# A change to a kernel

A Trainium2 kernel in raw Bass. Each change is traced through the code before it is run; then its result is given, and at the end why.

## The inputs

From the reference program:

~~~python
D_MODEL = 1024
BATCH = 1
SEQ = 1024
DEPTH = 2
DEC_BATCH = 1
DEC_SEQ = 32
PAST_LEN = 512
CHUNK = 64
Q_BLOCK = 128
D_HEAD = 64
H_A = (D_MODEL // 2) // D_HEAD
B_WIDTH = D_MODEL // 2
G_B = 4
B_CHUNK = 128
H_C = (D_MODEL // 2) // D_HEAD
KV_C = max(1, H_C // 4)
H_IDX = 4
D_IDX = 64
TOPK_MAX = 256
D_D = D_MODEL // 2
CONV_W = 3
D_FF = 4 * D_MODEL
N_EVEN = (DEPTH + 1) // 2
N_ODD = DEPTH // 2
EPS = 1e-6
NEG = -1e30
EVEN_SPLITS = (H_A * D_HEAD, H_A * D_HEAD, H_A * D_HEAD, B_WIDTH, B_WIDTH)
ODD_SPLITS = (H_C * D_HEAD, KV_C * D_HEAD, KV_C * D_HEAD, H_IDX * D_IDX, D_IDX, H_IDX, D_D, D_D, D_D)
EVEN_IN = sum(EVEN_SPLITS)
ODD_IN = sum(ODD_SPLITS)
MIX_OUT = H_A * D_HEAD + B_WIDTH
kernel_name = 'hybrid_streaming_encoder_step'
_drawn_inputs = setup_inputs
def setup_inputs(seed: int = 0) -> dict:
    key = jax.random.key(seed)
    ks = iter(jax.random.split(key, 32))
    def nrm(shape, scale=1.0):
        return jax.random.normal(next(ks), shape, jnp.float32) * scale
    def gain(shape):
        return 1.0 + 0.05 * nrm(shape)
    return {
        'x_prompt': nrm((BATCH, SEQ, D_MODEL)),
        'x_sample': nrm((DEC_BATCH, DEC_SEQ, D_MODEL)),
        'cache_a_k': nrm((N_EVEN, DEC_BATCH, PAST_LEN, H_A, D_HEAD)),
        'cache_a_v': nrm((N_EVEN, DEC_BATCH, PAST_LEN, H_A, D_HEAD)),
        'cache_c_k': nrm((N_ODD, DEC_BATCH, PAST_LEN, KV_C, D_HEAD)),
        'cache_c_v': nrm((N_ODD, DEC_BATCH, PAST_LEN, KV_C, D_HEAD)),
        'cache_c_kidx': nrm((N_ODD, DEC_BATCH, PAST_LEN, D_IDX)),
        'state_d_conv': nrm((N_ODD, DEC_BATCH, CONV_W - 1, D_D)),
        'norm_mix_g': gain((DEPTH, D_MODEL)),
        'norm_ffn_g': gain((DEPTH, D_MODEL)),
        'w_in_even': nrm((N_EVEN, D_MODEL, EVEN_IN), D_MODEL ** -0.5),
        'gq_a': gain((N_EVEN, D_HEAD)),
        'gk_a': gain((N_EVEN, D_HEAD)),
        'g_b': gain((N_EVEN, B_WIDTH)),
        'ws_b': nrm((N_EVEN, G_B, B_CHUNK, B_CHUNK), B_CHUNK ** -0.5),
        'bs_b': gain((N_EVEN, G_B, B_CHUNK)),
        'w_out_even': nrm((N_EVEN, MIX_OUT, D_MODEL), MIX_OUT ** -0.5),
        'w_in_odd': nrm((N_ODD, D_MODEL, ODD_IN), D_MODEL ** -0.5),
        'gq_c': gain((N_ODD, D_HEAD)),
        'gk_c': gain((N_ODD, D_HEAD)),
        'conv_w_d': nrm((N_ODD, CONV_W, D_D), CONV_W ** -0.5),
        'w_out_odd': nrm((N_ODD, MIX_OUT, D_MODEL), MIX_OUT ** -0.5),
        'w_ffn1': nrm((DEPTH, D_MODEL, D_FF), D_MODEL ** -0.5),
        'w_ffn2': nrm((DEPTH, D_FF, D_MODEL), D_FF ** -0.5),
    }
def setup_inputs(seed=0):
    import zlib
    import numpy as np
    out = dict(_drawn_inputs(seed))
    spreads = {}
    factors = {'gq_a': 4.208, 'gq_c': 8.0}
    for name, (base, spread) in spreads.items():
        noise = np.random.default_rng([zlib.crc32(name.encode()), seed]).standard_normal(out[name].shape)
        drawn = base * np.exp(spread * noise) if base else spread * noise
        out[name] = __import__('jax').numpy.asarray(drawn.astype(out[name].dtype))
    for name, factor in factors.items():
        out[name] = (out[name] * factor).astype(out[name].dtype)
    return out
~~~

## The kernel

This version passes the check below. Parts that the changes do not touch are left out, as marked.

~~~python
from contextlib import ExitStack
import concourse.bass as bass
from concourse import mybir
F32 = mybir.dt.float32
F32R = mybir.dt.float32r
BF16 = mybir.dt.bfloat16
I32 = mybir.dt.int32
ALU = mybir.AluOpType
ACT = mybir.ActivationFunctionType
P = 128
D = 1024
KT = D // P
TP, TS = 1024, 32
# ... lines 14 to 19 left out
HD = 64
# ... lines 21 to 26 left out
QC = 512
# ... lines 28 to 55 left out
def build_encoder(nc, dram):
    ctx = ExitStack()
    with ctx:
# ... lines 59 to 80 left out
        xtok = at("xtok", o_h, [P, NTT, D])
        rstd = at("rstd", o_e, [P, NT])
        ident = at("ident", o_f, [P, P])
# ... lines 84 to 99 left out
        abuf = at("abuf", o_h + 18432, [P, 9, QC])
        abuf2 = at("abuf2", o_h + 61440, [P, 3, QC])
        spr = at("spr", o_h + 18432, [P, 4, 2, QC], F32R)
        pair = [at(f"pair{i}", o, [P, 2, QC]) for i, o in enumerate((o_e + 13952, o_z + 20 * ZB, o_e + 5760))]
        zs = [abuf2[:, 0, :], abuf2[:, 1, :], abuf2[:, 2, :], abuf[:, 8, :], pair[0][:, 0, :], pair[0][:, 1, :]]
# ... lines 105 to 207 left out
        def pe_ffn(pe, u0, j0, blkh, c0, times):
# ... lines 209 to 217 left out
            def chunk(c, first_up=True, du=0, dj2=0, dh=0):
# ... lines 219 to 224 left out
                for m in range(KT):
                    gemm_tile(pe, j + m, u % 2, 2, m * P, D, P, lambda k, b: hid[:, c % 2, k, b, :], dj2)
# ... lines 227 to 231 left out
        def act_ffn(act, ch, j0, c0, times):
            for i, (b, c, n) in enumerate(((6, 0, 512), (7, 512, 512), (6, TP, TS))):
                act.wait_ge(ss_done, 3 * (times - 1) + i + 1)
                act.activation(rstd[:, c:c + n], PS[:, b, 0:n], ACT.Sqrt, bias=eps[:, 0:1],
                               scale=1.0 / D).then_inc(rt_done, 1)
# ... lines 237 to 314 left out
        xsq = at("xsq", o_z + 10 * ZB, [P, NTT, D])
        diag = at("diag", o_z + 19 * ZB, [P, NTT, P])
        def act_x_sums(act):
# ... lines 318 to 324 left out
            act.activation(xss[:, 1, :], xss[:, 0, :], ACT.Sqrt, bias=eps[:, 0:1], scale=1.0 / D).then_inc(xss_done, 1)
        def dve_x_diag(dve, ch):
            dve.wait_ge(xss_done, NTT + 1)
            ch.link(dve.reciprocal(xss[:, 0, :], xss[:, 1, :]))
            for i in range(NTT):
                dve.tensor_scalar(diag[:, i, :], ident[:, :], xss[:, 0, i:i + 1], None, ALU.mult).then_inc(xd_done, 1)
# ... lines 331 to 336 left out
        def act_norm(act, n):
# ... lines 338 to 343 left out
            else:
# ... lines 345 to 349 left out
                act.activation(tri3(rstd[:, :]), psz(j), ACT.Sqrt, bias=eps[:, 0:1],
                               scale=1.0 / D).then_inc(set_free[j % 2], 1)
# ... lines 352 to 458 left out
        def pe_turn(pe, bank, s, i):
            c0, m = tok(i)
            for t in range(4):
                mm = pe.transpose(PS[0:m, bank, t * P:(t + 1) * P], Z[:, s + t, c0:c0 + m], ident[:, :])
# ... lines 463 to 504 left out
        def pe_ws(pe):
            pe.wait_ge(ws_in, 32)
            pe.wait_ge(vb_read, NTT)
            for g in range(4):
                mm = pe.transpose(PS[:, 6, g * P:(g + 1) * P], wsb[:, g, :], ident[:, :])
# ... lines 510 to 626 left out
        a_z = sem("a_z")
        a_c = sem("a_c")
        a_q = sem("a_q")
        a_zc = sem("a_zc")
# ... lines 631 to 635 left out
        a_s = sem("a_s")
        a_t = sem("a_t")
# ... lines 638 to 640 left out
        def span(s):
            p, qc, kt, e = STEPS[s]
            return max(0, kt * P - qc * QC)
# ... lines 644 to 649 left out
        def pe_stick(pe):
# ... lines 651 to 653 left out
            for it in range(NS + 4):
                if it < NS:
                    p, qc, kt, e = STEPS[it]
                    if it >= 4:
                        pe.wait_ge(a_zc, it - 3)
                    if it % 24 == 0:
                        pe.wait_ge(a_q, 2 * p + 2)
                    c0 = span(it)
                    z = PS[:, it % 4, :]
                    mm = pe.matmul(z[:, c0:QC], Z[:, EK + p, kt * P:(kt + 1) * P],
                                   qpa[:, p % 2, e, qc * QC + c0:(qc + 1) * QC],
                                   start=True, stop=True, skip_group_check=True)
                    if kt >= 4 * qc:
                        mm = pe.matmul(z[:, c0:c0 + P], ident_r[:, :], dneg_r[:, :], start=False, stop=True,
                                       skip_group_check=True)
                    mm.then_inc(a_z, 1)
                s = it - 3
                if 0 <= s < NS:
                    p, qc, kt, e = STEPS[s]
                    pe.wait_ge(a_lo, s + 1)
                    if s >= 2:
                        pe.wait_ge(a_t, s - 1)
                    c0 = span(s)
                    for i in range(2):
                        mm = pe.matmul(PS[:, 4 + e, c0:QC], tri_r[:, :], spr[:, s % 4, i, c0:QC],
                                       start=(first(s) and i == 0), stop=True, skip_group_check=True)
                    mm.then_inc(a_s, 1)
                s = it - 4
                if 0 <= s < NS:
                    p, qc, kt, e = STEPS[s]
                    g = group_of(s)
                    c0 = span(s)
                    pe.wait_ge(a_w, s + 1)
                    if first(s) and g >= 2:
                        pe.wait_ge(a_o, g - 1)
                    if not last(s):
                        for i in range(2):
                            pe.matmul(PS[:, 4 + e, c0:QC], ctri_r[:, :], spr[:, s % 4, i, c0:QC], start=False,
                                      stop=True, skip_group_check=True)
                    h0 = (2 * p + e) * HD
                    pe.matmul(PS[64 * e:64 * e + 64, 6 + g % 2, c0:QC], vtok[:, kt, h0:h0 + HD],
                              zs[s % 6][:, c0:QC], start=first(s), stop=last(s),
                              skip_group_check=True).then_inc(a_pv, 1)
        def dve_stick(dve, ch):
            for x, y in ((tri_r, tri), (ctri_r, ctri), (ident_r, ident), (dneg_r, dneg)):
                dve.tensor_copy(x[:, :], y[:, :]).then_inc(a_c, 1)
            for it in range(NS + 4):
# ... lines 701 to 707 stand in the diff
                    dve.wait_ge(a_zc, it + 1)
                    if it >= 4:
                        dve.wait_ge(a_lo, it - 3)
                    dve.tensor_scalar(sp[it % 4][:, c0:QC], z, SPMAX, None, ALU.min).then_inc(a_min, 1)
                s = it - 1
                if 0 <= s < NS:
                    c0 = span(s)
                    dve.wait_ge(a_l, s + 1)
                    x = sp[s % 4][:, c0:QC]
                    dve.tensor_tensor(x, zs[s % 6][:, c0:QC], x, ALU.max).then_inc(a_sp, 1)
                s = it - 3
                if 0 <= s < NS:
                    c0 = span(s)
                    dve.wait_ge(a_s, s + 1)
                    z = zs[s % 6][:, c0:QC]
                    dve.scalar_tensor_tensor(z, PS[:, 4 + STEPS[s][3], c0:QC], -1.0, z,
                                             ALU.mult, ALU.add).then_inc(a_t, 1)
                s = it - 4
                if 0 <= s < NS and last(s) and STEPS[s][3] == 1:
                    p, qc, kt, e = STEPS[s]
                    g = group_of(s)
                    dve.wait_ge(a_pv, s + 1)
                    dve.tensor_copy(Z[:, EQ + p, qc * QC:(qc + 1) * QC], PS[:, 6 + g % 2, :]).then_inc(a_o, 1)
        def act_stick(act, ch):
            for it in range(NS + 4):
                if it < NS:
                    c0 = span(it)
                    act.wait_ge(a_min, it + 1)
                    x = sp[it % 4][:, c0:QC]
                    ch.link(act.activation(x, x, ACT.Exp))
                    act.activation(x, x, ACT.Ln, bias=1.0).then_inc(a_l, 1)
                s = it - 3
                if 0 <= s < NS:
                    c0 = span(s)
                    act.wait_ge(a_t, s + 1)
                    x = zs[s % 6][:, c0:QC]
                    act.activation(x, x, ACT.Exp).then_inc(a_w, 1)
                s = it - 1
                if 0 <= s < NS:
                    c0 = span(s)
                    act.wait_ge(a_sp, s + 1)
                    if s >= 4:
                        act.wait_ge(a_pv, s - 3)
                    act.activation(spr[:, s % 4, 0, c0:QC], sp[s % 4][:, c0:QC], ACT.Copy).then_inc(a_hi, 1)
        def pool_stick(pool):
            def queries(p):
                for e in range(2):
                    pool.tensor_scalar(qpa[:, p % 2, e, 0:TP], Z[:, EQ + p, 0:TP], heads[:, e:e + 1],
                                       HD * HD ** -0.5, ALU.mult, ALU.mult).then_inc(a_q, 1)
# ... lines 757 to 762 left out
            for s in range(NS):
# ... lines 764 to 768 left out
                pool.tensor_tensor(spr[:, s % 4, 1, c0:QC], sp[s % 4][:, c0:QC],
                                   spr[:, s % 4, 0, c0:QC].bitcast(F32), ALU.subtract).then_inc(a_lo, 1)
# ... lines 771 to 787 left out
        def pe_sample_stick(pe):
            pe.wait_ge(b_in, 32)
            pe.wait_ge(a_o, 8)
            for t in range(4):
                for i in range(PT):
                    mm = pe.transpose(PS[:, t, i * P:(i + 1) * P], kpt[:, i, t * P:(t + 1) * P], ident[:, :])
# ... lines 794 to 815 left out
            for hh in range(NH):
                e, p = hh % 2, hh // 2
                for kt in range(5):
                    m = P if kt < 4 else TS
                    v = vpt[:, kt, hh * HD:(hh + 1) * HD] if kt < 4 else vtok[0:TS, 8, hh * HD:(hh + 1) * HD]
                    mm = pe.matmul(PS[64 * e:64 * e + 64, 7, p * TS:(p + 1) * TS], v,
                                   sw[0:m, kt, e * P + p * TS:e * P + (p + 1) * TS], start=(kt == 0), stop=(kt == 4))
            mm.then_inc(b_pv, 1)
        def dve_sample_stick(dve, ch):
            for t in range(4):
                dve.wait_ge(b_kt, t + 1)
                dve.tensor_copy(kpT[:, t, :], PS[:, t, :]).then_inc(b_kr, 1)
            for kt in range(5):
                n = P if kt < 4 else TS
                dve.wait_ge(b_z, kt + 1)
                b0 = 4 + 2 * (kt % 2)
                ch.link(dve.tensor_scalar(sz[0:n, kt, :].rearrange("p (e c) -> p e c", e=2),
                                          PS[0:n, b0:b0 + 2, 0:P], HD ** -0.5, None, ALU.mult))
                if kt == 4:
                    x = sz[0:TS, kt, :].rearrange("p (h q) -> p h q", h=NH)
                    ch.link(dve.tensor_tensor(x, x, dneg[0:TS, 0:TS].unsqueeze(1).to_broadcast([TS, NH, TS]), ALU.add))
                dve.scalar_tensor_tensor(sl[0:n, kt, :], sz[0:n, kt, :], -1.0, sz[0:n, kt, :], ALU.mult,
                                         ALU.min).then_inc(b_na, 1)
            dve.wait_ge(out_k, 32)
            for kt in range(5):
                n = P if kt < 4 else TS
                dve.wait_ge(b_l, kt + 1)
                dve.scalar_tensor_tensor(ssp[0:n, kt, :], sz[0:n, kt, :], 0.0, sl[0:n, kt, :],
                                         ALU.max, ALU.add).then_inc(b_sp, 1)
            for kt in range(5):
                n = P if kt < 4 else TS
                dve.wait_ge(b_s, kt + 1)
                dve.scalar_tensor_tensor(sw[0:n, kt, :], PS[0:n, kt, 0:SW], -1.0, sz[0:n, kt, :],
                                         ALU.mult, ALU.add).then_inc(b_t, 1)
            dve.wait_ge(b_pv, 1)
            dve.tensor_copy(Z[:, EQ:EQ + 4, TP:NT],
                            PS[:, 7, 0:P].rearrange("p (t q) -> p t q", t=4)).then_inc(att_a, 1)
        def act_sample_stick(act, ch):
            for kt in range(5):
                n = P if kt < 4 else TS
                act.wait_ge(b_na, kt + 1)
                x = sl[0:n, kt, :]
                ch.link(act.activation(x, x, ACT.Exp))
                act.activation(x, x, ACT.Ln, bias=1.0).then_inc(b_l, 1)
            for kt in range(5):
                n = P if kt < 4 else TS
# ... lines 862 to 868 stand in the diff
        vptc = r2("vptc", 37888, [P, PT, P])
        kptc = r2("kptc", 39936, [P, 2, PT, P])
        m01 = r2("m01", 44032, [P, 2, 256])
        sel = Z[:, 6:9, 0:D]
        cinp = r2("cinp", 46080, [P, 4, NT + 4])
        st = r2("st", 63040, [P, 4, 72])
        yc = at("yc", o_z + OC * ZB, [P, NT + 2])
        ytap = at("ytap", o_z + (OC + 2) * ZB, [P, NT + 2])
        zslot = lambda name, s, shape: at(name, o_z + s * ZB, shape)
        rl = [zslot("rl0", 9, [P, D]), zslot("rl1", 10, [P, D])]
        qiP = zslot("qiP", 16, [P, 4, NT])
        kiD = zslot("kiD", 11, [P, NT])
        kipT = zslot("kipT", 12, [P, PAST])
        kitok = zslot("kitok", 13, [P, NTT, HD])
        kipt = zslot("kipt", 14, [P, PT, P])
        kic = zslot("kic", 15, [P, NTT, 68])
        reach = at("reach", o_z + 6 * ZB, [P, SC_S + PAST + TS], BF16)
        pT = [at(f"pT{i}", o, [P, D]) for i, o in enumerate((o_z + 6 * ZB, o_z + 6 * ZB + 4096,
                                                             o_z + OH * ZB, o_z + OH * ZB + 4096))]
        kS = Z[:, 8, :]
        kip_in, kid_in = sem("kip_in"), sem("kid_in")
        i_tp, i_rd = sem("i_tp"), sem("i_rd")
        i_mm, i_relu, i_acc = sem("i_mm"), sem("i_relu"), sem("i_acc")
        ki_out, out_c = sem("ki_out"), sem("out_c")
        sel_done = sem("sel_done")
        sel_free = sem("sel_free")
        spread4o = zslot("spread4o", 8, [P, 4, P])
        O_SQ = [8, 19, 20, 8, 19]
        cand_set, act_count = sem("cand_set"), sem("act_count")
        c_tp, c_rd = sem("c_tp"), [sem("c_rd_dve"), sem("c_rd_act")]
        ks_in, cp_in, cst_in = sem("ks_in"), sem("cp_in"), sem("cst_in")
        cv_done, y_done = sem("cv_done"), sem("y_done")
        c_l, c_m, c_e, c_t, c_pv = (sem(x) for x in ("c_logits", "c_max", "c_exp", "c_turned", "c_pv"))
        c_pt = [sem("c_pt_act"), sem("c_pt_dve")]
        c_r, c_n, c_at = sem("c_recip"), sem("c_norm"), sem("c_at")
        NPAIR = 36
        ROWS = [P] * 6 + [TS]
        SC0 = [SCORE0[b] for b in range(2, 8)] + [SC_S]
        SCN = [P * (b + 1) for b in range(2, 8)] + [PAST + TS]
        ACT_BLOCKS, DVE_BLOCKS = (5, 4, 3), (2, 1, 6, 0)
        def banks(b, n, m):
            return PS[0:m, b:b + 2, :].rearrange("p b n -> p (b n)")[:, 0:n]
        def act_z_evac(act, j0, s0, n, func):
            Zf = Z[:, :, :].rearrange("p s n -> p (s n)")
            with act.Fori(0, n // 2) as i:
# ... lines 914 to 917 left out
        def pe_odd(pe):
# ... lines 919 to 923 left out
            for i in range(PT):
                mm = pe.transpose(PS[:, 2, i * P:(i + 1) * P], kipt[:, i, :], ident[:, :])
            mm.then_inc(i_tp, 1)
            for i in range(NTT):
                c0, m = tok(i)
                mm = pe.transpose(PS[0:m, i // 7, (i % 7) * 68:(i % 7 + 1) * 68], Z[0:68, OKI, c0:c0 + m],
                                  ident[0:68, 0:68])
            mm.then_inc(i_tp, 1)
            pe.wait_ge(i_rd, 7)
            pe.wait_ge(kid_in, 16)
            for n in range(28):
                bi, hh = n // 4, n % 4
                if n >= 4:
                    pe.wait_ge(i_relu, n - 3)
                b0 = 2 * (n % 4)
                if bi < 6:
                    b = bi + 2
                    q = qiP[:, hh, b * P:(b + 1) * P]
                    for c in range(0, SCN[bi], 512):
                        w = min(512, SCN[bi] - c)
                        mm = pe.matmul(PS[:, b0 + c // 512, 0:w], q, kiD[:, c:c + w], start=True, stop=True)
                else:
                    q = qiP[:, hh, TP:NT]
                    pe.matmul(PS[0:TS, b0, :], q, kipT[:, :], start=True, stop=True)
                    mm = pe.matmul(PS[0:TS, b0 + 1, 0:TS], q, kiD[:, TP:NT], start=True, stop=True)
                mm.then_inc(i_mm, 1)
            pe.wait_ge(i_relu, 28)
            with pe.Fori(0, 4) as i:
                for s in range(2):
                    gemm_in_unit(pe, U_OIN + 2 + s, J_OIN + 2 * s, du=i * 2, dj2=i * 2)
            pe_sums(pe, [Z[:, x, :] for x in O_SQ[:4]], J_OS, 12, used=2)
            pe_sums(pe, [Z[:, O_SQ[4], :]], J_OS + 1, 16)
            gemm_in_unit(pe, U_OIN + 10, J_OIN + 18)
            pe_spread4(pe, spread4o, Z[:, 6, :], J_OR, 2)
            pe_spread(pe, Z[:, 7, :], J_OR + 4, 1, 3)
            evacuated(pe, J_OOUT - 1)
            evacuated(pe, J_OOUT - 2)
            pe.wait_ge(sel_done, 1)
            for n in range(6):
                s = OV if n < 3 else OK
                for t in range(3):
                    i = (n % 3) * 3 + t
                    c0, m = tok(i)
                    mm = pe.transpose(PS[0:m, n, t * P:(t + 1) * P], Z[:, s, c0:c0 + m], ident[:, :])
                mm.then_inc(c_tp, 1)
            pe.wait_ge(cp_in, 80)
            for n in range(2):
                for i in range(PT):
                    mm = pe.transpose(PS[:, 6 + n, i * P:(i + 1) * P], kptc[:, n, i, :], ident[:, :])
# ... lines 973 to 979 stand in the diff
                    c0, m = tok(b)
                    if it >= 1:
                        pe.wait_ge(c_m, 2 * it)
                    if b < 8:
                        for c in range(0, (b + 1) * P, 512):
                            w = min(512, (b + 1) * P - c)
                            for e in range(2):
                                keys = Z[:, OK, :] if g == e else kS
                                r = slice(64 * e, 64 * e + 64)
                                mm = pe.matmul(PS[:, 2 * e + c // 512, 0:w], Z[r, OQ + p, c0:c0 + P], keys[r, c:c + w],
                                               start=True, stop=True)
                                if c + w == (b + 1) * P:
                                    mm.then_inc(c_l, 1)
                    else:
                        for e in range(2):
                            r = slice(64 * e, 64 * e + 64)
                            pe.matmul(PS[0:TS, 2 * e, :], Z[r, OQ + p, TP:NT], kpTc[r, 0 if g == e else 1, :],
                                      start=True, stop=True)
                        for e in range(2):
                            keys = Z[:, OK, :] if g == e else kS
# ... lines 1000 to 1011 stand in the diff
            b, e = t // 8, t % 2
            pe.wait_ge(c_n, t + 1)
            if t >= 1:
                pe.wait_ge(c_pt[1 - e], (t - 1) // 2 + 1)
# ... lines 1016 to 1027 stand in the diff
            g = p // 2
            for e in range(2):
                pe.wait_ge(c_pt[e], i + 1)
            if p == 0 and b >= 2:
                pe.wait_ge(c_at, b - 1)
            n, m = (b + 1, P) if b < 8 else (5, TS)
            for kt in range(n):
                for e in range(2):
                    w = pT[(2 * i + e) % 4]
                    if b < 8:
                        w, v = w[:, kt * P:(kt + 1) * P], vtc[:, kt, g * HD:(g + 1) * HD]
                    elif kt < 4:
                        w, v = w[:, kt * TS:(kt + 1) * TS], vptc[:, kt, g * HD:(g + 1) * HD]
                    else:
                        w, v = w[0:TS, kt * TS:(kt + 1) * TS], vtc[0:TS, 8, g * HD:(g + 1) * HD]
                    mm = pe.matmul(PS[64 * e:64 * e + 64, 6 + b % 2, p * P:p * P + m], v, w,
                                   start=(kt == 0), stop=(kt == n - 1))
            mm.then_inc(c_pv, 1)
        def act_odd(act, ch):
            for t in range(2):
                act.wait_ge(job_done, J_OI + t + 1)
                act.activation(tri3(qiP[:, 2 * t, :]), psz(J_OI + t), ACT.Copy, scale=heads[:, 0:1])
                act.activation(tri3(qiP[:, 2 * t + 1, :]), psz(J_OI + t), ACT.Copy,
                               scale=heads[:, 1:2]).then_inc(set_free[(J_OI + t) % 2], 1)
            act.wait_ge(job_done, J_OI + 3)
            act.activation(tri3(kiD[0:64, :]), psz(J_OI + 2)[0:64], ACT.Copy)
            act.activation(tri3(Z[0:68, OKI, :]), psz(J_OI + 2)[0:68], ACT.Copy)\
               .then_inc(set_free[(J_OI + 2) % 2], 1)
            for n in range(28):
                bi = n // 4
                act.wait_ge(i_mm, n + 1)
                if n >= 2:
                    act.wait_ge(i_acc, n - 1)
                m = ROWS[bi]
                act.activation(rl[n % 2][0:m, 0:SCN[bi]], banks(2 * (n % 4), SCN[bi], m), ACT.Relu,
                               scale=HD * HD ** -0.5).then_inc(i_relu, 1)
            act.wait_ge(i_acc, 28)
            act.wait_ge(ki_out, 32)
            def count(n):
                act.wait_ge(cand_set, n + 1)
                for bi in ACT_BLOCKS:
                    r = slice(SC0[bi], SC0[bi] + SCN[bi])
                    act.activation(reach[:, r], score[:, r], ACT.Sign, scale=-1.0, bias=bs_[:, n % 2, bi:bi + 1],
                                   accum_out=bs_[:, 2, bi:bi + 1]).then_inc(act_count, 1)
            count(0)
            count(1)
            n = 2
            for t in range(12):
                for _ in range(2 + t % 2):
                    count(n)
                    n += 1
                act.wait_ge(job_done, J_OIN + t + 1)
                act.activation(tri3(Z[:, (OQ if t < 6 else OB - 6) + t, :]), psz(J_OIN + t),
                               ACT.Copy).then_inc(set_free[(J_OIN + t) % 2], 1)
            act_z_evac(act, J_OIN + 12, OB + 6, 4, ACT.Copy)
            act.wait_ge(sel_free, 1)
            for t in range(5):
                if t >= 3:
                    act.wait_ge(sq_used, t - 2)
                act.activation(Z[:, O_SQ[t], :], Z[:, OQ + t, :], ACT.Square).then_inc(zsq, 1)
# ... lines 1088 to 1104 stand in the diff
            x = pT[t % 4]
            eng.wait_ge(c_t, t + 1)
            if t >= 4:
                eng.wait_ge(c_pv, t // 2 - 1)
            pieces = ((x[:, 0:(b + 1) * P], banks(4, (b + 1) * P, P)),) if b < 8 else \
                     ((x[0:TS, P:P + TS], PS[0:TS, 4, P:P + TS]), (x[:, 0:P], PS[:, 4, 0:P]))
            for dst, src in pieces:
                ins = eng.activation(dst, src, ACT.Copy) if e == 0 else eng.tensor_copy(dst, src)
            ins.then_inc(c_pt[e], 1)
        def dve_odd(dve, ch):
            dve.wait_ge(i_tp, 1)
            dve.tensor_copy(kipT[:, :], PS[:, 2, :]).then_inc(i_rd, 1)
            dve.wait_ge(i_tp, 2)
            for i0, n, m, b in ((0, 7, P, 0), (7, 1, P, 1), (8, 1, TS, 1)):
                c = (i0 - 7 * b) * 68
                src = PS[0:m, b, c:c + n * 68].rearrange("p (i d) -> p i d", d=68)
                dve.tensor_copy(kitok[0:m, i0:i0 + n, :], src[:, :, 0:HD]).then_inc(i_rd, 1)
                dve.tensor_scalar(wi[0:m, i0:i0 + n, :], src[:, :, HD:68], SC_UP * 4 ** -0.5, None, ALU.mult).then_inc(i_rd, 1)
            dve.wait_ge(i_rd, 7)
            for n in range(28):
                bi, hh = n // 4, n % 4
                m = ROWS[bi]
                tile = bi + 2 if bi < 6 else 8
                s = score[0:m, SC0[bi]:SC0[bi] + SCN[bi]]
                x, w = rl[n % 2][0:m, 0:SCN[bi]], wi[0:m, tile, hh:hh + 1]
                dve.wait_ge(i_relu, n + 1)
                if hh == 0:
                    dve.tensor_scalar(s, x, w, None, ALU.mult).then_inc(i_acc, 1)
                else:
                    dve.wait_ge(i_acc, n)
                    dve.scalar_tensor_tensor(s, x, w, s, ALU.mult, ALU.add).then_inc(i_acc, 1)
                if hh == 3 and bi < 6:
                    dve.wait_ge(i_acc, n + 1)
                    ch.link(dve.memset(score[0:64, SC0[bi] + SCN[bi] - 64:SC0[bi] + SCN[bi]], NEG))
            CNT, KV, KEPT, THR, UP, LOW = range(2, 8)
            f = lambda r, a=0, b=7: bs_[:, r, a:b]
            u = lambda r, a=0, b=7: bs_[:, r, a:b].bitcast(I32)
            dve.wait_ge(i_acc, 28)
            ch.mark(dve.memset(f(CNT), 0.0))
            ch.mark(dve.memset(u(THR), -1))
            for bi in range(7):
                n, k = SCN[bi], TOPK if bi < 6 else TOPK_S
                ch.mark(dve.memset(bs_[:, KV, bi:bi + 1], float(n - 2 * k + 1 if bi in ACT_BLOCKS else n - k)))
            dve.memset(u(0), 0).then_inc(cand_set, 1)
            ch.sync()
            for n in range(32):
# ... lines 1151 to 1187 left out
            ch.link(dve.scalar_tensor_tensor(f(UP), f(KEPT), 0.0, f(UP), ALU.is_gt, ALU.mult))
            for bi in range(7):
                r, m = slice(SC0[bi], SC0[bi] + SCN[bi]), ROWS[bi]
                ch.mark(dve.memset(bs_[:, KV, bi:bi + 1], float(TOPK if bi < 6 else TOPK_S)))
                ch.mark(dve.tensor_scalar(reach[0:m, r], score[0:m, r], bs_[0:m, UP, bi:bi + 1], 0.0,
                                          ALU.is_ge, ALU.add, accum_out=bs_[0:m, CNT, bi:bi + 1]))
            ch.sync()
            ch.link(dve.tensor_tensor(u(KEPT), f(CNT), f(KV), ALU.is_ge))
            ch.link(dve.copy_predicated(u(THR), u(KEPT), u(UP)))
            GT = CNT
            for bi in range(7):
                m, n = ROWS[bi], SCN[bi]
                s = score[0:m, SC0[bi]:SC0[bi] + n]
                gt, eq, rank = (sel[0:m, r, 0:n] for r in range(3))
                thr = bs_[0:m, THR, bi:bi + 1]
                ch.link(dve.tensor_scalar(gt, s, thr, 0.0, ALU.is_gt, ALU.add, accum_out=bs_[0:m, GT, bi:bi + 1]))
                ch.link(dve.tensor_tensor(bs_[0:m, GT, bi:bi + 1], bs_[0:m, KV, bi:bi + 1],
                                          bs_[0:m, GT, bi:bi + 1], ALU.subtract))
                ch.link(dve.tensor_scalar(eq, s, thr, None, ALU.is_equal))
                ch.link(dve.tensor_tensor_scan(rank, eq, eq, 0.0, ALU.add, ALU.max))
                ch.link(dve.scalar_tensor_tensor(eq, rank, bs_[0:m, GT, bi:bi + 1], eq, ALU.is_le, ALU.mult))
                ch.link(dve.tensor_tensor(gt, gt, eq, ALU.add))
                ins = dve.tensor_scalar(s, gt, -1.0, BIG, ALU.add, ALU.mult)
                if bi < 6:
                    ch.link(ins)
            ins.then_inc(sel_free, 1)
            dve_recip(dve, Z[:, 6, :], J_OS, 4)
            dve_recip(dve, Z[:, 7, :], J_OS + 1, 1)
            dve_spread4(dve, ch, spread4o)
            dve.wait_ge(job_done, J_OR)
            ch.link(dve.memset(m01[:, :, :], 0.0))
            ch.link(dve.memset(m01[0:64, 0, 64:128], NEG))
            dve.memset(m01[0:64, 1, 192:256], NEG).then_inc(sel_done, 1)
            dve.wait_ge(sel_done, 1)
            dve_scale(dve, OQ, G_QC, J_OR, 4)
            dve_scale(dve, OK, G_KC, J_OR + 4, 1)
            for n in range(6):
                x = vtc if n < 3 else ktc
                dve.wait_ge(c_tp, n + 1)
                i = (n % 3) * 3
                if n % 3 < 2:
                    dve.tensor_copy(x[:, i:i + 3, :], PS[:, n, 0:3 * P].rearrange("p (i d) -> p i d", i=3)).then_inc(c_rd[0], 1)
                else:
                    dve.tensor_copy(x[:, 6:8, :], PS[:, n, 0:2 * P].rearrange("p (i d) -> p i d", i=2)).then_inc(c_rd[0], 1)
                    dve.tensor_copy(x[0:TS, 8, :], PS[0:TS, n, 2 * P:3 * P]).then_inc(c_rd[0], 1)
# ... lines 1233 to 1239 stand in the diff
                    dve.wait_ge(c_e, 2 * i + 2)
                    dve.reciprocal(st[0:m, 2, 2 * i:2 * i + 2], st[0:m, 1, 2 * i:2 * i + 2]).then_inc(c_r, 1)
                if it < NPAIR:
                    b = it // 4
                    m, n = (P, (b + 1) * P) if b < 8 else (TS, PAST + TS)
                    mask = m01[:, b, 0:n] if b < 2 else score[0:m, SC0[b - 2]:SC0[b - 2] + n]
# ... lines 1246 to 1258 stand in the diff
                    dve.tensor_copy(Z[:, OQ:OQ + 4, c0:c0 + m],
                                    PS[:, 6 + b % 2, :].rearrange("p (k q) -> p k q", k=4)[:, :, 0:m]).then_inc(c_at, 1)
            dve_mix(dve, 4, [0, 1, 2, 3, 9, 10, 11, 12])
            dve_pre_ffn(dve, 3, J_OOUT)
        def pool_odd(pool):
            pool.wait_ge(sel_done, 1)
            pool.memset(cinp[:, :, 0:2], 0.0).then_inc(cv_done, 1)
            pool.wait_ge(cst_in, 32)
            evacuated(pool, J_OOUT - 1)
            evacuated(pool, J_OOUT - 2)
            for z0, z1, c in ((0, TP, 2), (TP, NT, TP + 4)):
                pool.tensor_tensor(cinp[:, :, c:c + z1 - z0], Z[:, OC:OC + 4, z0:z1], Z[:, OH:OH + 4, z0:z1],
                                   ALU.mult).then_inc(cv_done, 1)
            pool.wait_ge(cv_done, 3)
            def conv(n):
                k, n = n // 7, n % 7
                if n or k:
                    pool.wait_ge(y_done, 7 * k + n)
                w = gv[:, G_CW + 4 * ((n + 1) // 2) + k:G_CW + 4 * ((n + 1) // 2) + k + 1] if n < 5 else None
                if n == 0:
                    ins = pool.tensor_scalar(yc[:, :], cinp[:, k, 0:NT + 2], w, 1.0, ALU.mult, ALU.mult)
                elif n in (1, 3):
                    j = (n + 1) // 2
                    ins = pool.tensor_scalar(ytap[:, :], cinp[:, k, j:j + NT + 2], w, 1.0, ALU.mult, ALU.mult)
                elif n in (2, 4):
                    ins = pool.tensor_tensor(yc[:, :], yc[:, :], ytap[:, :], ALU.add)
                else:
                    z0, z1, y0 = (0, TP, 0) if n == 5 else (TP, NT, TP + 2)
                    z = Z[:, OB + k, z0:z1]
                    ins = pool.tensor_tensor(z, z, yc[:, y0:y0 + z1 - z0], ALU.mult)
                ins.then_inc(y_done, 1)
            for i in range(NPAIR):
# ... lines 1291 to 1297 stand in the diff
        def sp_odd(sp_, weights):
            w = cols(dram["w_in_odd"][0])
            def unit(n):
                c, width = ODD_UNITS[n]
                weights(U_OIN + n, w[:, :, c:c + width], width)
            unit(0)
            unit(1)
            ki = dram["cache_c_kidx"][0, 0].rearrange("(i p) d -> p i d", p=P)
            sp_.wait_ge(job_done, J_N2 + 1)
            for e in range(2):
                sp_.dma_start(kipt[:, :, 64 * e:64 * e + 64], ki).then_inc(kip_in, 16)
            evacuated(sp_, J_OI + 2)
            sp_.dma_start(kiD[64:128, :], Z[0:64, OKI, :]).then_inc(kid_in, 16)
            unit(2)
            unit(3)
            sp_.wait_ge(i_rd, 7)
            sp_.dma_start(dram["new_c_kidx_prompt"][0, 0].rearrange("(i p) d -> p i d", p=P),
                          kitok[:, 0:8, :]).then_inc(ki_out, 16)
            sp_.dma_start(dram["new_c_kidx_sample"][0, 0], kitok[0:TS, 8, :]).then_inc(ki_out, 16)
            for n in range(4, 11):
                unit(n)
            for n in range(2):
                weights(U_OOUT + n, cols(dram["w_out_odd"][0])[:, :, n * 256:(n + 1) * 256])
            sp_.wait_ge(job_done, J_OR)
            kc = dram["cache_c_k"][0, 0].rearrange("(i p) g d -> g p i d", p=P)
            for n in range(2):
                for g in range(2):
                    e = g if n == 0 else 1 - g
                    sp_.dma_start(kptc[:, n, :, 64 * e:64 * e + 64], kc[g]).then_inc(cp_in, 16)
            sp_.dma_start(vptc[:, :, :], dram["cache_c_v"][0, 0].rearrange("(i p) g d -> p i (g d)", p=P)).then_inc(cp_in, 16)
            sp_.wait_ge(sel_done, 1)
            for j in range(2):
                sp_.dma_start(cinp[:, :, TP + 2 + j], dram["state_d_conv"][0, 0, j].rearrange("(k p) -> p k", p=P),
                              allow_slow_non_contiguous=True).then_inc(cst_in, 16)
            evacuated(sp_, J_OOUT - 1)
            evacuated(sp_, J_OOUT - 2)
            sp_.dma_start(kS[64:128, :], Z[0:64, OK, :]).then_inc(ks_in, 16)
            sp_.dma_start(kS[0:64, :], Z[64:128, OK, :]).then_inc(ks_in, 16)
            sp_.wait_ge(c_rd[0], 8)
            for name, x in (("new_c_v", vtc), ("new_c_k", ktc)):
                sp_.dma_start(dram[name + "_prompt"][0, 0].rearrange("(i p) g d -> p i (g d)", p=P),
                              x[:, 0:8, :]).then_inc(out_c, 16)
                sp_.dma_start(dram[name + "_sample"][0, 0].rearrange("t g d -> t (g d)"),
                              x[0:TS, 8, :]).then_inc(out_c, 16)
            sp_.wait_ge(cv_done, 3)
            for name, c in (("prompt", TP), ("sample", NT + 2)):
# ... lines 1344 to 1424 left out
        def _(pool):
            pool.memset(ident[:, :], 0.0).then_inc(pool_step, 1)
# ... lines 1427 to 1430 left out
            pool.affine_select(out=ident[:, :], in_=ident[:, :], compare_op=ALU.not_equal, fill=1.0, base=0,
# ... lines 1432 to 1514 left out
        def _(dve):
# ... lines 1516 to 1519 left out
            ch.link(dve.memset(heads[0:64, 0:1], 1.0 / HD))
            ch.link(dve.memset(heads[64:128, 1:2], 1.0 / HD))
# ... lines 1522 to 1550 left out
        def _(pe):
            pe.wait_ge(consts, CONSTS)
            for i in range(NTT):
# ... lines 1554 to 1557 left out
                for k in range(KT):
                    mm = pe.transpose(PS[:, 2 * (i % 4) + k // 4, (k % 4) * P:(k % 4) * P + m],
                                      xtok[0:m, i, k * P:(k + 1) * P], ident[0:m, 0:m])
# ... lines 1561 to 1576 left out
            for i in range(NTT):
# ... lines 1578 to 1580 left out
                for k in range(KT):
                    mm = pe.transpose(PS[0:m, 2 * (i % 4) + k // 4, (k % 4) * P:(k % 4 + 1) * P],
                                      xT[:, k, c0:c0 + m], ident[:, :])
# ... lines 1584 to 1587 left out
_OUTS = [("y_prompt", (1, TP, D)), ("y_sample", (1, TS, D)),
         ("new_a_k_prompt", (1, 1, TP, NH, HD)), ("new_a_v_prompt", (1, 1, TP, NH, HD)),
         ("new_a_k_sample", (1, 1, TS, NH, HD)), ("new_a_v_sample", (1, 1, TS, NH, HD)),
         ("new_b_v_sample", (1, 1, TS, 512)),
         ("new_c_k_prompt", (1, 1, TP, 2, HD)), ("new_c_v_prompt", (1, 1, TP, 2, HD)),
         ("new_c_kidx_prompt", (1, 1, TP, HD)),
         ("new_c_k_sample", (1, 1, TS, 2, HD)), ("new_c_v_sample", (1, 1, TS, 2, HD)),
         ("new_c_kidx_sample", (1, 1, TS, HD)),
# ... lines 1596 to 1612 left out
~~~

## The check

Each version is built for the chip and then run in the instruction-level simulator with its race detector on. The run must end, and the outputs must be finite and agree with the reference within bounds. A version can fail by a data race, a semaphore race, a deadlock, NaN or inf, wrong values, a read of memory that it has not written, or a refusal by the build. The simulator fills memory that was never written with NaN and refuses most reads of bytes that still belong to an earlier tile. The race detector takes semaphore waits and drains, with what follows from them, as order. Queue order serves between TensorE's matmuls and transposes, except in the row-tile case below; on another engine it does not order a compute instruction's write after an earlier compute instruction's read, whatever the distance. It also counts as data races, when nothing orders them, two engines on one PSUM bank and 32-partition quadrant, reads included; two matmuls from different row tiles of one tiling mode into one bank and quadrant; and two Pool instructions in which different Q7 cores both read or both write the same 16 partitions, the cores being counted from each operand's start partition. A wait on an engine's compute instruction covers its earlier compute instructions. Most reads of SBUF or PSUM bytes last written under another tensor's name are refused, padding included.

## Change 1, to the kernel above

~~~diff
--- before.py
+++ after.py
@@ -701,7 +701,7 @@
                 if it < NS:
                     c0 = span(it)
                     dve.wait_ge(a_z, it + 1)
-                    z = zs[it % 6][:, c0:QC]
+                    z = zs[it % 4][:, c0:QC]
                     if it >= 6:
                         dve.wait_ge(a_pv, it - 5)
                     dve.tensor_copy(z, PS[:, it % 4, c0:QC]).then_inc(a_zc, 1)
@@ -862,7 +862,7 @@
                 act.wait_ge(b_t, kt + 1)
                 act.activation(sw[0:n, kt, :], sw[0:n, kt, :], ACT.Exp).then_inc(b_w, 1)
         r2 = lambda name, off, shape, dt=F32: at(name, o_h + off, shape, dt)
-        Lb = r2("Lb", 0, [P, 6, D])
+        Lb = r2("Lb", 0, [P, 4, D])
         vtc = r2("vtc", 24576, [P, NTT, P])
         ktc = r2("ktc", 29184, [P, NTT, P])
         kpTc = r2("kpTc", 33792, [P, 2, PAST])
@@ -973,7 +973,7 @@
                 mm.then_inc(c_tp, 1)
             pe.wait_ge(c_rd[0], 10)
             pe.wait_ge(ks_in, 32)
-            for it in range(NPAIR + 3):
+            for it in range(NPAIR + 2):
                 if it < NPAIR:
                     b, p = it // 4, it % 4
                     g = p // 2
@@ -1000,12 +1000,12 @@
                             r = slice(64 * e, 64 * e + 64)
                             pe.matmul(PS[0:TS, 2 * e + 1, 0:TS], Z[r, OQ + p, TP:NT], keys[r, TP:NT],
                                       start=True, stop=True).then_inc(c_l, 1)
+                if 0 <= it - 1 < NPAIR:
+                    pe_p_turns(pe, 2 * (it - 1))
                 if 0 <= it - 2 < NPAIR:
-                    pe_p_turns(pe, 2 * (it - 2))
-                if 0 <= it - 3 < NPAIR:
-                    pe_pv(pe, it - 3)
-                if 0 <= it - 2 < NPAIR:
-                    pe_p_turns(pe, 2 * (it - 2) + 1)
+                    pe_pv(pe, it - 2)
+                if 0 <= it - 1 < NPAIR:
+                    pe_p_turns(pe, 2 * (it - 1) + 1)
             pe.wait_ge(c_at, 9)
             pe_outproj(pe, U_OOUT, J_OOUT, 4)
         def pe_p_turns(pe, t):
@@ -1016,12 +1016,12 @@
             if b < 8:
                 for kt in range(b + 1):
                     mm = pe.transpose(PS[:, 4 + kt // 4, (kt % 4) * P:(kt % 4 + 1) * P],
-                                      Lb[:, t % 6, kt * P:(kt + 1) * P], ident[:, :])
+                                      Lb[:, t % 4, kt * P:(kt + 1) * P], ident[:, :])
             else:
                 for kt in range(5):
                     w = P if kt < 4 else TS
                     mm = pe.transpose(PS[0:w, 4, kt * TS:(kt + 1) * TS],
-                                      Lb[0:TS, t % 6, kt * P:kt * P + w], ident[0:TS, 0:TS])
+                                      Lb[0:TS, t % 4, kt * P:kt * P + w], ident[0:TS, 0:TS])
             mm.then_inc(c_t, 1)
         def pe_pv(pe, i):
             b, p = i // 4, i % 4
@@ -1088,17 +1088,17 @@
             act_root(act, Z[:, 6, :], J_OS, 4)
             act_root(act, Z[:, 7, :], J_OS + 1, 1)
             act_z_evac(act, J_OIN + 18, OB + 10, 2, ACT.Copy)
-            for it in range(NPAIR + 2):
-                if it >= 2:
-                    pt_out(act, 2 * (it - 2))
+            for it in range(NPAIR + 1):
                 if it < NPAIR:
                     m, n = (P, (it // 4 + 1) * P) if it < 32 else (TS, PAST + TS)
                     for e in range(2):
                         t = 2 * it + e
-                        x = Lb[0:m, t % 6, 0:n]
+                        x = Lb[0:m, t % 4, 0:n]
                         act.wait_ge(c_m, t + 1)
                         act.activation(x, x, ACT.Exp, scale=-1.0, bias=st[0:m, 0, t:t + 1],
                                        accum_out=st[0:m, 1, t:t + 1]).then_inc(c_e, 1)
+                if it >= 1:
+                    pt_out(act, 2 * (it - 1))
             act_mix(act, 4, [0, 1, 2, 3, 9, 10, 11, 12], c_at, 9, out_c, 128)
         def pt_out(eng, t):
             b, e = t // 8, t % 2
@@ -1233,7 +1233,7 @@
             for n in range(2):
                 dve.wait_ge(c_tp, 7 + n)
                 dve.tensor_copy(kpTc[:, n, :], PS[:, 6 + n, :]).then_inc(c_rd[0], 1)
-            for it in range(NPAIR + 4):
+            for it in range(NPAIR + 3):
                 if 1 <= it <= NPAIR:
                     i = it - 1
                     m = P if i < 32 else TS
@@ -1246,13 +1246,13 @@
                     for e in range(2):
                         t = 2 * it + e
                         dve.wait_ge(c_l, t + 1)
-                        if t >= 6:
-                            dve.wait_ge(c_t, t - 5)
-                        dve.tensor_tensor_reduce(Lb[0:m, t % 6, 0:n], banks(2 * e, n, m), mask, -HD ** -0.5, 3e38,
+                        if t >= 4:
+                            dve.wait_ge(c_t, t - 3)
+                        dve.tensor_tensor_reduce(Lb[0:m, t % 4, 0:n], banks(2 * e, n, m), mask, -HD ** -0.5, 3e38,
                                                  ALU.add, ALU.min, st[0:m, 0, t:t + 1]).then_inc(c_m, 1)
-                if 2 <= it < NPAIR + 2:
-                    pt_out(dve, 2 * (it - 2) + 1)
-                if it >= 7 and it % 4 == 3:
+                if 1 <= it < NPAIR + 1:
+                    pt_out(dve, 2 * (it - 1) + 1)
+                if it >= 6 and it % 4 == 2:
                     b = it // 4 - 1
                     c0, m = tok(b)
                     dve.wait_ge(c_pv, 4 * b + 4)
@@ -1291,7 +1291,7 @@
                 m, n = (P, (i // 4 + 1) * P) if i < 32 else (TS, PAST + TS)
                 pool.wait_ge(c_r, i + 1)
                 for t in (2 * i, 2 * i + 1):
-                    x = Lb[0:m, t % 6, 0:n]
+                    x = Lb[0:m, t % 4, 0:n]
                     pool.tensor_scalar(x, x, st[0:m, 2, t:t + 1], 1.0, ALU.mult, ALU.mult).then_inc(c_n, 1)
                 if i < 28:
                     conv(i)
~~~

### Trace

1. The hunks, in order.
 - `dve_stick`: the destination of the score copy goes from `zs[it % 6]` to `zs[it % 4]`. It touches the `zs` slots, PSUM banks 0 to 3, and `a_z`, `a_pv`, `a_zc`.
 - `Lb`: 6 rows become 4, at the same offset 0 of the `o_h` area.
 - `pe_odd`: the trip count goes from NPAIR + 3 to NPAIR + 2; turns move to `it - 1` and PV to `it - 2`.
 - `pe_p_turns`: reads `Lb[:, t % 4]`.
 - `act_odd`: the exponential now precedes `pt_out`, which moves to `it - 1`.
 - `dve_odd`: trip count NPAIR + 3, `c_t` distance 4, `pt_out` at `it - 1`, and the `c_at` copy at `it % 4 == 2` from 6 on.
 - `pool_odd`: normalises `Lb[0:m, t % 4]`.

2. The first hunk: who else names a `zs` slot? The unchanged users are `dve.tensor_tensor(x, zs[s % 6][:, c0:QC], x, ALU.max)`, the `scalar_tensor_tensor` on `zs[s % 6]`, the ACT Exp on `zs[s % 6]`, and PE's PV, which takes `zs[s % 6][:, c0:QC]`. So the producer uses modulus 4 and every consumer uses modulus 6. For steps 0 to 3 the two agree: slots 0, 1, 2, 3. At step 4 the producer writes slot 0 while the consumers of step 4 look at slot 4. At step 5 the producer writes slot 1 and the consumers use slot 5.

3. Is slot 0 free when DVE writes it on trip 4? Step 0's uses of slot 0 include the following.
 - Trip 0: the DVE copy into it.
 - Trip 1: the DVE max reads it.
 - Trip 3: the DVE `scalar_tensor_tensor` updates it in place and increments `a_t` to 1.
 - ACT trip 3: `act.wait_ge(a_t, s + 1)` with s = 0, then Exp reads and writes slot 0 and increments `a_w` to 1.
 - PE trip 4: `pe.wait_ge(a_w, s + 1)`, then PV reads slot 0 and increments `a_pv` to 1.
 
 A safe reuse of slot 0 therefore needs `a_w` 1, and `a_pv` 1 for the PE read.

4. What does DVE wait on before its write on trip 4? The lines are `dve.wait_ge(a_z, it + 1)`, that is `a_z` >= 5, then `if it >= 6: dve.wait_ge(a_pv, it - 5)`, which is skipped at 4 and 5. Does `a_z` 5 bring `a_w` along? The fifth `a_z` increment is on PE's last matmul into the score bank on trip 4. PE issued before it the scores of trips 0 to 3 and the carry matmuls of s = 0 on trip 3. The waits passed in this loop by then are `a_q`, `a_zc` >= 1, and `a_lo` >= 1. The wait on `a_w` >= 1 stands later in trip 4, after the score matmul.
 
 `a_lo` 1 comes from Pool after `spr` for step 0. It leads back to ACT's `a_hi` 1, which ACT issues at its trip 1, before its Exp on slot 0 at trip 3. None of these covers that Exp.

5. Do earlier DVE waits cover it? Through trip 3, DVE has waited for `a_z` 4, `a_zc` 4, `a_l` 3 and `a_s` 1. `a_l` 3 is ACT's Ln of trip 2. `a_s` 1 is PE's carry matmul of step 0, which precedes `a_t` 1 and hence the Exp of slot 0. At trip 4 the only wait before the copy is `a_z` 5. So the DVE `tensor_copy` into slot 0 and the ACT Exp reading and writing slot 0 are unordered.

6. Do they address the same columns? `zs[0]` is `abuf2[:, 0, :]`, one row of 512 fp32 values. The copy covers `c0:QC` with `c0 = span(4)`, the Exp covers `c0:QC` with `span(0)`. STEPS is left out. `span` is `max(0, kt * P - qc * QC)`, and the diagonal case `kt >= 4 * qc` gives at most 3 * 128 = 384 if `kt` stays within the query block. Both ranges end at 512, so columns 384 to 511 are shared whatever the step order. The overlap is certain.

7. Does timing hide it? ACT starts the Exp of step 0 when DVE's last instruction of trip 3 completes, and DVE proceeds straight to the trip 4 copy, whose scores PE may issue early because `a_zc` 1 was met long before. The two run side by side, and the detector goes by semaphore order in any case. PE's PV read of slot 0 on trip 4 is unordered with the same copy.

8. What follows on trip 5? DVE reads `zs[4]`, which is `pair[0][:, 0, :]`, for the max of step 4, although this loop no longer writes that slot. Whether those bytes were written earlier, and under which name, is in left-out lines; a read of foreign or unwritten bytes is possible. It comes one trip after the unordered copy. If neither fault stopped the run, step 4 would use wrong scores.

9. The `Lb` ring: does depth 4 hold? DVE writes `t % 4` after `c_t` >= t - 3, so the transposes of t - 4 have finished. Those waited `c_n`, hence Pool's normalisation, hence `c_r`, hence ACT's Exp. All earlier users of the row are covered. At t = 4 (trip 2) the wait is `c_t` 1, from PE trip 1.

10. Does the shortened pipeline deadlock? PE trip 1: scores after `c_m` 2, then turn 0 needs `c_n` 1. That comes from Pool after `c_r` 1, issued by DVE at the start of trip 1 after `c_e` 2 from ACT trip 0. Turn 1 needs `c_pt[0]` 1, which ACT gives on trip 1 after its exponentials. Those need `c_m` 4, from DVE trip 1 after `c_l` 3 and 4, which PE has already issued as that trip's scores. DVE's `pt_out` of t = 1 needs `c_t` 2, then available. A middle trip, 10: PV of pair 8 (b = 2, p = 0) needs `c_at` 1, made by DVE on trip 6 after `c_pv` 4 from PE trip 5. No cycle appears.

11. The last trips: PE's range(38) ends at trip 37, with PV of pair 35 bringing `c_pv` to 36. DVE's range(39) ends at 38: `38 % 4 == 2`, b = 38 // 4 - 1 = 8, and it waits for `c_pv` 36. The nine `c_at` increments arise at trips 6, 10, ... 38. ACT's range(37) does `pt_out` of t = 70 on trip 36, as needed. `Lb` shrinks to 4 * 4096 = 16384 bytes, while `vtc` stays at 24576, so no new overlap arises.

12. Weighing: the `Lb` pipeline change holds. The first hunk alone breaks the stick attention, which runs earlier. The first fault met is trip 4's copy into `zs[0]` against ACT's Exp of step 0, unordered on every schedule. The possible stale read of `zs[4]` comes after it, and wrong values later still. The forecast is a data race.

Verdict before the run: it fails with a data race (chance of passing: 2 in 100).

### Result

The version failed with a data race.

~~~text
RaceCondition: Single-core race (core 0)
WRITE(abuf2_78) without proper synchronization with prior op WRITE(abuf2_78) which is DVE instruction #119, but this WRITE is only synchronized with DVE instructions through #116.
Prior Instruction I-3071 : DVE TensorScalarPtr wait:S[a_s]>=1 out=[dt.float32@abuf2_78_set+384:[[1536, 128], [1, 128]]] in=[dt.float32@PS_set+2432:[[4096, 128], [1, 128]], -1, dt.float32@abuf2_78_set+384:[[1536, 128], [1, 128]]] op0=AluOpType.mult reverse0=False op1=AluOpType.add reverse1=False apply_transpose=False is_tensor_scalar_addr=False is_scalar_tensor_tensor=True is_tensor_tensor_scan=False negate_second_output=False  update:S[a_t]++1
Current Instruction I-3073 : DVE TensorCopy wait:S[a_z]>=5 out=[dt.float32@abuf2_78_set+128:[[1536, 128], [1, 384]]] in=[dt.float32@PS_set+128:[[4096, 128], [1, 384]]]  update:S[a_zc]++1
~~~

## Trying a fix

Step 2's modulus mismatch is the fault. The message shows an earlier-listed pair than step 5's: trip 3's `scalar_tensor_tensor` (DVE #119) against trip 4's copy, both on `abuf2` slot 0, ordered only through #116. Writer and consumers need modulus 6 again, which the `a_pv` wait already guards.

~~~diff
--- before.py
+++ after.py
@@ -702,5 +702,5 @@
                     c0 = span(it)
                     dve.wait_ge(a_z, it + 1)
-                    z = zs[it % 4][:, c0:QC]
+                    z = zs[it % 6][:, c0:QC]
                     if it >= 6:
                         dve.wait_ge(a_pv, it - 5)
~~~

Step 4 now lands in `zs[4]`, where its consumers look, and slot 0 returns at trip 6 behind `a_pv` >= 1, which follows the `scalar_tensor_tensor`, the Exp and the PV. The remaining risk is the `Lb` pipeline, which this run never reached. Recounted, row reuse behind `c_t` >= t - 3, the `pT` waits on `c_pv`, and the nine `c_at` copies hold without a cycle, so a pass is likely. Chance of passing: 94 in 100.

The patched version passed the check.

The pass confirms that the restored `% 6` removes the reported race and that the four-row `Lb` pipeline holds together with it; no run tested any of the `Lb` hunks alone, and the patched version was not run on a chip. The patch cures the fault. It takes back the first hunk's one line and keeps the rest of the change. The printed code shows no other place that needs mending; the left-out lines were checked only by the run.

## Why change 1 failed

The deciding rule comes from the message: queue order on DVE does not order these two writes; a semaphore wait or a drain must. Before the change, the ring's six slots matched the `a_pv` wait's distance of six.

By the code a chip is harmed as well: the copy has no wait for step 0's Exp and PV on its slot, and step 4's max, `scalar_tensor_tensor`, Exp and PV use `zs[4]`, where its scores were not put (not run).

The trace in hindsight. Steps 2 to 5 decided it: mismatched moduli, and a trip 4 copy with no wait for slot 0's users.

Step 2, "every consumer uses modulus 6", is false: the min into `sp[it % 4]` reads `z`, the modulo 4 slot.

Step 12, "The first fault met is trip 4's copy into `zs[0]` against ACT's Exp of step 0", is false: the message pairs the copy with DVE's own `scalar_tensor_tensor` of step 0. Step 3 listed that write but steps 4 to 7 did not test it against the copy.

Step 6 rested on left-out STEPS; the message gives `span(0)` = 384 and `span(4)` = 128. Step 8's stale `zs[4]` read was not reached, and the patched version lacks it. Its "this loop no longer writes that slot" holds only for the copy: step 4's `scalar_tensor_tensor` still writes `zs[4]`, after that max. The patched version keeps the four-row `Lb` pipeline and passed, which supports steps 9 to 11.

To carry over. When a ring's modulus changes, check that every user of a step still names the same slot, and that each reuse at the new depth is ordered after the slot's earlier uses, including the same engine's own earlier in-place writes.
